# A change to a kernel

A Trainium2 kernel in raw Bass. Each change is traced through the code before it is run; then its result is given, and at the end why.

## The inputs

From the reference program:

~~~python
D_MODEL = 1024
BATCH = 1
SEQ = 512
DEPTH = 2
DEC_BATCH = 1
DEC_SEQ = 64
PAST_LEN = 256
CHUNK = 64
EPS = 1e-6
ROPE_THETA = 10000.0
D_FF = 2816
NEG = -1e30
MLP_CHUNK = 128
A_GROUPS = 4
A_GDIM = 64
A_WIDTH = A_GROUPS * A_GDIM
B_HEADS = 8
B_KV_HEADS = 2
B_HEAD_DIM = 64
B_GROUP = B_HEADS // B_KV_HEADS
B_Q = B_HEADS * B_HEAD_DIM
B_KV = B_KV_HEADS * B_HEAD_DIM
WINDOW = 128
C_HEADS = 4
C_Q_LORA = 384
C_KV_LORA = 128
C_NOPE = 64
C_ROPE = 32
C_V = 64
MLA_Q_BLOCK = 128
SPLIT_SIZES = (A_WIDTH, A_WIDTH, B_Q, B_KV, B_KV, C_Q_LORA, C_KV_LORA, C_ROPE)
D_IN = sum(SPLIT_SIZES)
D_MIX = A_WIDTH + B_Q + C_HEADS * C_V
kernel_name = "hymba_chunk_stream_encoder_step"
_drawn_inputs = setup_inputs
def setup_inputs(seed: int = 0) -> dict:
    key = jax.random.key(seed)
    ks = iter(jax.random.split(key, 32))
    def nrm(shape, scale):
        return jax.random.normal(next(ks), shape, jnp.float32) * scale
    def gain(shape):
        return 1.0 + nrm(shape, 0.02)
    swa_c = min(WINDOW, PAST_LEN)
    return {
        "x_prompt": nrm((BATCH, SEQ, D_MODEL), 1.0),
        "x_sample": nrm((DEC_BATCH, DEC_SEQ, D_MODEL), 1.0),
        "cache_swa_k": nrm((DEPTH, DEC_BATCH, swa_c, B_KV_HEADS, B_HEAD_DIM), 1.0),
        "cache_swa_v": nrm((DEPTH, DEC_BATCH, swa_c, B_KV_HEADS, B_HEAD_DIM), 1.0),
        "cache_mla_ckv": nrm((DEPTH, DEC_BATCH, PAST_LEN, C_KV_LORA), 1.0),
        "cache_mla_kpe": nrm((DEPTH, DEC_BATCH, PAST_LEN, C_ROPE), 1.0),
        "norm_ffn1": gain((DEPTH, D_MODEL)),
        "w1_gate": nrm((DEPTH, D_MODEL, D_FF), D_MODEL ** -0.5),
        "w1_up": nrm((DEPTH, D_MODEL, D_FF), D_MODEL ** -0.5),
        "w1_down": nrm((DEPTH, D_FF, D_MODEL), D_FF ** -0.5),
        "norm_mix": gain((DEPTH, D_MODEL)),
        "w_in": nrm((DEPTH, D_MODEL, D_IN), D_MODEL ** -0.5),
        "cm_w_s": nrm((DEPTH, A_GROUPS, MLP_CHUNK, MLP_CHUNK), MLP_CHUNK ** -0.5),
        "cm_b": 1.0 + nrm((DEPTH, A_GROUPS, MLP_CHUNK), 0.1),
        "swa_sink": nrm((DEPTH, B_HEADS), 0.5),
        "mla_norm_q": gain((DEPTH, C_Q_LORA)),
        "mla_w_uq": nrm((DEPTH, C_Q_LORA, C_HEADS * (C_NOPE + C_ROPE)), C_Q_LORA ** -0.5),
        "mla_w_uk": nrm((DEPTH, C_HEADS, C_KV_LORA, C_NOPE), C_KV_LORA ** -0.5),
        "mla_w_uv": nrm((DEPTH, C_HEADS, C_KV_LORA, C_V), C_KV_LORA ** -0.5),
        "mla_norm_kv": gain((DEPTH, C_KV_LORA)),
        "w_out": nrm((DEPTH, D_MIX, D_MODEL), D_MIX ** -0.5),
        "norm_ffn2": gain((DEPTH, D_MODEL)),
        "w2_gate": nrm((DEPTH, D_MODEL, D_FF), D_MODEL ** -0.5),
        "w2_up": nrm((DEPTH, D_MODEL, D_FF), D_MODEL ** -0.5),
        "w2_down": nrm((DEPTH, D_FF, D_MODEL), D_FF ** -0.5),
        "norm_final": gain((D_MODEL,)),
    }
def setup_inputs(seed=0):
    import zlib
    import numpy as np
    out = dict(_drawn_inputs(seed))
    spreads = {}
    factors = {'norm_ffn1': 4.591,
     'swa_sink': 64.0,
     'mla_norm_q': 8.0,
     'mla_norm_kv': 2.875,
     'norm_ffn2': 5.832,
     'norm_final': 7.832,
     'cache_swa_k': 4.142,
     'cache_swa_v': 3.46,
     'cache_mla_ckv': 6.667,
     'cache_mla_kpe': 8.0,
     'cm_b': 4.206}
    for name, (base, spread) in spreads.items():
        noise = np.random.default_rng([zlib.crc32(name.encode()), seed]).standard_normal(out[name].shape)
        drawn = base * np.exp(spread * noise) if base else spread * noise
        out[name] = __import__('jax').numpy.asarray(drawn.astype(out[name].dtype))
    for name, factor in factors.items():
        out[name] = (out[name] * factor).astype(out[name].dtype)
    return out
~~~

## The kernel

This version passes the check below. Parts that the changes do not touch are left out, as marked.

~~~python
from contextlib import ExitStack
import concourse.bass as bass
import numpy as np
from concourse import mybir
F32 = mybir.dt.float32
F32R = mybir.dt.float32r
ACT = mybir.ActivationFunctionType
ALU = mybir.AluOpType
AX_X = mybir.AxisListType.X
P = 128
D_MODEL, D_FF, DEPTH = 1024, 2816, 2
SEQ, DEC = 512, 64
# ... lines 13 to 15 left out
KD = D_MODEL // P
KF = D_FF // P
# ... lines 18 to 32 left out
RAW, RING = 2, 4
SLOT = 8 * P
WIN = ["k", "v", "q0", "q1", "q2", "q3", "va0", "va1", "u0", "u1", "ckv", "cq0", "cq1", "cq2", "kpe", "qn"]
DOWN_SLOTS = 2 * KD
F1D = 0
ZIN = F1D + DOWN_SLOTS
AB = ZIN + len(WIN)
CC = AB + 6
F2D = CC + 2
SLOTS = F2D + DOWN_SLOTS
KEY_SLOT = ZIN + WIN.index("kpe")
assert all(x % RING == 0 for x in (F1D, ZIN, AB, F2D, SLOTS))
MP = KF // 2
SETS = 2 * MP
KP = KD // 2
PHASE = 7 * SETS
A11, A12, S1, S2, S3, S4, A22 = range(7)
# ... lines 50 to 52 left out
DOWN_K = 7
# ... lines 54 to 60 left out
def down_first(n):
    return (15, 15, 0, 0)[n] if n < 4 else (0, 15)[n % 2]
def down_tile_of(n):
    return n % 2 if n < 4 else n // 2
def down_unit(g, j):
    return ((0 if g % 2 else 4) + j) % 8
def down_set(ph, g):
    return 4 * ph + g
def seat(p):
    return p % 2 if p < 2 else 1 - p % 2
PRODUCTS = {A11: (B11, ALONE, None), A12: (B21, FIRST, 0), S1: (T1, SECOND, 0), S2: (T2, FIRST, 1),
            S3: (T3, SECOND, 1), S4: (B22, THIRD, 0), A22: (T4, THIRD, 1)}
# ... lines 73 to 77 left out
def set_number(layer, w, i, b):
    return layer * (2 * SETS) + (w * SETS + b) + 2 * i
def slot_dmas(s):
    if AB + 2 <= s < CC:
        return 2
    if ZIN <= s < AB:
        return {"q": 2, "kpe": 1 + KQ, "qn": KQ}.get(WIN[s - ZIN][:1] if WIN[s - ZIN][0] == "q" and WIN[s - ZIN] != "qn" else WIN[s - ZIN], 1)
    return 1
def slot_size(s):
    if F1D <= s < ZIN or F2D <= s < SLOTS:
        return DOWN_K * P
    if ZIN <= s < AB:
        return {"kpe": KD * C_ROPE + KQ * P, "qn": 2 * KQ * P}.get(WIN[s - ZIN], SLOT)
    return SLOT
def raw_from(s):
    return P if F1D <= s < ZIN or F2D <= s < SLOTS else 0
RAW_PER_LAYER = [sum(slot_dmas(s) for s in range(SLOTS) if s % RAW == r) for r in range(RAW)]
def raw_goal(layer, s, ahead):
    n = sum(slot_dmas(x) for x in range(s % RAW, s % SLOTS + 1, RAW))
    return (layer + s // SLOTS) * (16 * RAW_PER_LAYER[s % RAW]) + 16 * n + ahead * (16 // RAW)
# ... lines 98 to 111 left out
MIX = [t.partition("@")[0] for t in PLAN]
# ... lines 113 to 157 left out
SLOT_STEPS = {ZIN + n: [f"z:{z}"] for n, z in enumerate(WIN)}
SLOT_STEPS[ZIN + WIN.index("kpe")].append("qp")
SLOT_STEPS[ZIN + WIN.index("qn")] = ["qn:0", "qn:1"]
# ... lines 161 to 164 left out
for slots in (SLOT_ENDS, SLOT_STARTS):
    order = [slots[s] for s in MIX if s in slots]
    assert order == sorted(order) and len(order) == CC - ZIN
# ... lines 168 to 203 left out
def before_in_pair(step):
    at = MIX.index(step)
    return last_in_pair(MIX[:at], psum_pair(step))
# ... lines 207 to 252 left out
def build(nc, a, outs):
    ctx = ExitStack()
    with ctx:
        def at(name, shape, dtype, offset):
# ... lines 257 to 261 left out
        RING_BYTES = RING * SLOT * 4
        arena_len = ACT_BYTES + X_BYTES + TEMP_BYTES + RAW * SLOT * 4 + 2 * RING_BYTES
# ... lines 264 to 268 left out
        high0 = raw0 + RAW * SLOT * 4
        low0 = high0 + RING_BYTES
        raw = [at(f"raw{r}", [P, SLOT], F32, raw0 + r * SLOT * 4) for r in range(RAW)]
        wh = [at(f"w_high{r}", [P, SLOT], F32R, high0 + r * SLOT * 4) for r in range(RING)]
# ... lines 273 to 275 left out
        def raw_keys(s):
            return raw[s % RAW][:, 0:KD * C_ROPE].rearrange("p (k c) -> p k c", k=KD)
        wl = [at(f"w_low{r}", [P, SLOT], F32R, low0 + r * SLOT * 4) for r in range(RING)]
# ... lines 279 to 303 left out
        xh = at("x_high", [P, KD, NT], F32R, x0)
        xl = at("x_low", [P, KD, NT], F32R, x0 + KD * U)
        fh = at("hidden_high", [P, KF, NT], F32R, act0 + KF * U)
        fl = at("hidden_low", [P, KF, NT], F32R, act0)
        hid = at("hidden", [P, KF, NT], F32, act0)
        UNIT = 7 * HALF * 4
        unit_at = [x0, x0 + 2 * UNIT, act0 + 22 * U, act0 + 22 * U + 2 * UNIT]
        tr = [at(f"t_parts{g}", [P, 2, 2, 7, HALF], F32R, unit_at[2 * g]) for g in range(2)]
        tf = [at(f"t_full{g}", [P, 2, 2, 7, HALF], F32, unit_at[2 * g]) for g in range(2)]
        acc = [at(f"outputs{b}", [P, 8, HALF], F32, (act0 + 36 * U, x0 + 4 * UNIT)[b]) for b in range(2)]
        b12 = at("b12", [P, KP, 2, HALF], F32R, act0 + 9 * U)
        x_even = at("x_even", [P, KP, HALF], F32, act0 + 2 * U)
        x_odd = at("x_odd", [P, KP, 2, HALF], F32, act0 + 4 * U)
        set_raw = [at("set_raw0", [P, KP, 2, 2 * P], F32, raw0), at("set_raw1", [P, KP, 2, 2 * P], F32, act0 + 40 * U)]
        ch = at("chunk_high", [P, 8, KP, P], F32R, high0)
        cl = at("chunk_low", [P, 8, KP, P], F32R, low0)
        cf = at("chunk_sum", [P, 8, KP, P], F32, low0)
        td = at("down_parts", [P, 4, 2, 3, HALF], F32R, x0)
        tdf = at("down_full", [P, 4, 2, 3, HALF], F32, x0)
        down_raw = at("down_raw", [P, 4, 2, 2 * P], F32, x0 + 4 * 2 * 3 * HALF * 4)
        down_acc = at("down_sums", [P, 5, HALF], F32, x0 + 4 * 2 * 3 * HALF * 4 + 4 * 2 * 2 * P * 4)
        y_in = at("y_in", [P, KD, NT], F32, x0)
        cursor = [act0]
        def mix(name, shape, dtype=F32):
            t = at(name, shape, dtype, cursor[0])
# ... lines 329 to 342 left out
        cqh = at("cq_high", [P, KQ, NT], F32R, cq_at)
        cql = at("cq_low", [P, KQ, NT], F32R, cq_at + KQ * U)
# ... lines 345 to 348 left out
        ws = at("w_s", [P, A_GROUPS, P], F32, pT0_at)
        ck = at("cache_k", [P, P], F32, pT0_at + 3072)
        ckpe4 = at("cache_kpe4", [P, 2, 4, C_ROPE], F32, pT0_at + 4096)
# ... lines 352 to 369 left out
        work = at("work", [P, NT], F32, temp0)
        zr = [sq_tmp, at("z_swapped1", [P, NT], F32, temp0 + U)]
        squares = [at(f"square{m}", [P, NT], F32, act0 + (2 * KD + m) * U) for m in range(6)] + [sq_tmp, at("square7", [P, NT], F32, x0 + 4 * UNIT + 2 * HALF * 4)]
# ... lines 373 to 385 left out
        x_tok = at("x_tok", [P, 5, D_MODEL], F32, act0)
        g_rows = at("gain_rows", [LATE_ROW + N_GAINS - EARLY_ROWS, P], F32, act0 + 14 * U)
        y_tok = at("y_tok", [P, 5, D_MODEL], F32, act0)
# ... lines 389 to 392 left out
            return t.rearrange("p (a n) -> p a n", a=2)
        def flat(p):
            return ps[p][:, :, :].rearrange("p a n -> p (a n)")
        def sem(name):
            return ctx.enter_context(nc.semaphore(name))
        waits_passed = sem("waits_passed")
        raw_loaded = [sem(f"raw_loaded{r}") for r in range(RAW)]
        high_ready, low_ready, slot_used = sem("high_ready"), sem("low_ready"), sem("slot_used")
        key_high, key_low = sem("key_high"), sem("key_low")
        ident_in, consts_in, gain_rows_in = sem("ident_in"), sem("consts_in"), sem("gain_rows_in")
        late_rows_in = sem("late_gain_rows_in")
        x_in = [sem(f"x_in{f}") for f in range(4)]
        x_sample_in = sem("x_sample_in")
        first_in = sem("first_half_in")
        const_made, gains_T, gains_ready = sem("const_made"), sem("gains_transposed"), sem("gains_ready")
        xT_done = sem("xT_done")
        h_ready, xh_ready, x_ready = sem("h_ready"), sem("xh_ready"), sem("x_ready")
        sq_folded = sem("sq_folded")
        sq_made, sq_added = sem("sq_made"), sem("sq_added")
        sum_done, root_done, rms_ready = sem("sum_done"), sem("root_done"), sem("rms_ready")
        g_scaled, silu_done, prod_ready = sem("g_scaled"), sem("silu_done"), sem("prod_ready")
        set_in = [sem(f"set_in{b}") for b in range(2)]
        chunk_high, chunk_sum, chunk_used = sem("chunk_high"), sem("chunk_sum"), sem("chunk_used")
        low_by_dve, low_by_pool = sem("low_by_dve"), sem("low_by_pool")
        left_made, out_made = sem("left_made"), sem("out_made")
        b12_high, b12_ready = sem("b12_high"), sem("b12_ready")
        t_even, t_odd, t_sum = sem("t_even"), sem("t_odd"), sem("t_sum")
        t_high = [sem(f"t_high{n}") for n in range(4)]
        t_ready = [sem(f"t_ready{n}") for n in range(7)]
        fh_ready, f_ready = sem("hidden_high_ready"), sem("hidden_ready")
        c_part_done = sem("c_part_done")
        cleared = sem("sq_sum_cleared")
        pe_step, act_step, dve_step = sem("pe_step"), sem("act_step"), sem("dve_step")
        sign_made = sem("sign_made")
        mix_in, table_in, mix_stored = sem("mix_in"), sem("table_in"), sem("mix_stored")
        y_done, y_stored, y_scale = sem("y_done"), sem("y_stored"), sem("y_scale")
        rms_spread, scale_made = sem("rms_spread"), sem("scale_made")
        y_ready, out_scaled = sem("y_ready"), sem("out_scaled")
# ... lines 431 to 436 stand in the diff
        dt_sum, dt_high, dt_ready = sem("down_t_sum"), sem("down_t_high"), sem("down_t_ready")
        h_by_act, plain_low = sem("h_by_act"), sem("plain_low")
        def stand_alone(eng):
            eng.sem_inc(waits_passed, 1)
        def slot_done(eng, layer, s, ahead=0):
            eng.wait_ge(slot_used, layer * SLOTS + ahead + (RING + s + 1))
        def pe_did(eng, layer, name):
            if name in SLOT_ENDS:
                slot_done(eng, layer, SLOT_ENDS[name])
            else:
                eng.wait_ge(pe_step, layer * len(PE_STEPS) + (PE_STEPS.index(name) + 1))
        def act_did(eng, layer, name):
            eng.wait_ge(act_step, layer * len(ACT_STEPS) + (ACT_STEPS.index(name) + 1))
        def dve_did(eng, layer, name):
            eng.wait_ge(dve_step, layer * len(DVE_STEPS) + (DVE_STEPS.index(name) + 1))
        def updates(layer, phase):
            return KD + layer * (3 * KD) + KD * phase
        MIX_IN_FIRST = 16 * 17
        N_MIX_IN = MIX_IN_FIRST + 16 * 3
        N_STORES = 9
        block = ctx.enter_context(nc.Block())
        @block.sync
        def _(sp):
            sp.dma_start(ident[:, :], a["const"][0]).then_inc(ident_in, 16)
            def rows(name):
                return a[name].rearrange("l (m p) -> (l m) p", p=P)
            sp.dma_start(g_rows[0:EARLY_ROWS, :], rows("norm_ffn1")).then_inc(gain_rows_in, 16)
            sp.dma_start(x_tok[0:DEC, 4, :], a["x_sample"][0]).then_inc(x_sample_in, 16)
            late = LATE_ROW - EARLY_ROWS
            for row, name in ((G_MIX, "norm_mix"), (G_FFN2, "norm_ffn2"), (G_Q, "mla_norm_q"), (G_KV, "mla_norm_kv")):
                src = rows(name)
                sp.dma_start(g_rows[late + row:late + row + src.shape[0], :], src).then_inc(late_rows_in, 16)
            sp.dma_start(g_rows[late + 2 * KD:late + 3 * KD, :], a["norm_final"].rearrange("(m p) -> m p", p=P)).then_inc(late_rows_in, 16)
            def constants():
                sp.dma_start(mean_d[:, :], a["const"][3]).then_inc(consts_in, 16)
                sp.dma_start(rot64[:, :], a["const"][1]).then_inc(consts_in, 16)
                for r in (0, C_ROPE):
                    sp.dma_start(rep32[r:r + C_ROPE, :], a["const"][4, 0:C_ROPE]).then_inc(consts_in, 16)
            def into(s, layer, ahead, pairs):
                sp.wait_ge(low_ready, layer * SLOTS + ahead + (s + 1))
                stand_alone(sp)
                assert len(pairs) == slot_dmas(s)
                for dst, src in pairs:
                    sp.dma_start(dst, src).then_inc(raw_loaded[s % RAW], 16)
            def tiles(s, n, k0=0):
                return raw[s % RAW][:, k0 * P:(k0 + n) * P].rearrange("p (k c) -> p k c", c=P)
            def gate_up(layer, w, w_up, w_gate):
# ... lines 484 to 488 left out
                sp.wait_ge(low_ready, layer * SLOTS + ((F1D, F2D)[w] + RAW))
# ... lines 490 to 500 left out
                if w == 0:
                    sp.wait_ge(slot_used, layer * SLOTS + RING)
# ... lines 503 to 508 left out
                for b in range(2):
                    sp.wait_ge(low_by_pool, 2 * set_number(layer, w, 0, b) + 2)
                    load(1, b)
                with sp.Fori(2, MP) as i:
                    for b in range(2):
                        sp.wait_ge(low_by_dve, 5 * set_number(layer, w, i, b) - 5)
                        sp.wait_ge(low_by_pool, 2 * set_number(layer, w, i, b) - 2)
                        load(i, b)
                sp.wait_ge(low_by_dve, 5 * set_number(layer, w, MP - 1, 1))
                sp.wait_ge(low_by_pool, 2 * set_number(layer, w, MP - 1, 1))
                stand_alone(sp)
            def down(layer, base_slot, w, phase):
                def plain(n):
                    k0, m = down_first(n), down_tile_of(n)
                    src = w[layer, k0 * P:(k0 + DOWN_K) * P, m * P:(m + 1) * P].rearrange("(k p) n -> p k n", p=P)
                    into(base_slot + n, layer, 0, [(tiles(base_slot + n, DOWN_K, 1), src)])
                def block_set(g):
                    d = down_set(phase, g)
# ... lines 527 to 545 left out
            def w_in(layer, zs_):
# ... lines 547 to 550 left out
                for z in zs_:
                    s = ZIN + WIN.index(z)
# ... lines 553 to 557 left out
                    elif z in ("kpe", "qn"):
                        uq = a["mla_w_uq"][layer].rearrange("(k p) (h n) -> p k h n", p=P, n=C_NOPE + C_ROPE)
                        r = raw[s % RAW]
# ... lines 561 to 573 left out
            def mix_loads(layer):
                sp.wait_ge(slot_used, layer * SLOTS + (RING + ZIN))
# ... lines 576 to 613 left out
            def w_out(layer, part, n):
                w = a["w_out"][layer]
                def wide(s, k):
                    return raw[s % RAW][:, :].rearrange("p (k c) -> p k c", k=k)
# ... lines 618 to 637 left out
            def feed_mixing(layer):
                w_in(layer, WIN[:RING])
# ... lines 640 to 650 left out
            for layer in range(DEPTH):
                gate_up(layer, 0, a["w1_up"], a["w1_gate"])
                down(layer, F1D, a["w1_down"], 2 * layer)
                feed_mixing(layer)
                gate_up(layer, 1, a["w2_up"], a["w2_gate"])
                down(layer, F2D, a["w2_down"], 2 * layer + 1)
# ... lines 657 to 659 left out
                dst = outs[0][0, t0:t0 + n, :] if t < 4 else outs[1][0]
                sp.dma_start(dst, y_tok[0:n, t, :]).then_inc(y_stored, 16)
            sp.wait_ge(mix_stored, 16 * N_STORES * DEPTH)
            sp.wait_ge(y_stored, 16 * len(TILES))
        @block.gpsimd
        def _(pool):
            pool.sem_inc(low_ready, RAW)
            low_of = lambda s, n: dict(out=wl[s % RING][:, 0:n], in0=raw[s % RAW][:, raw_from(s):raw_from(s) + n],
                                       in1=wh[s % RING][:, 0:n].bitcast(F32), op=ALU.subtract)
            def low(layer, s, ahead):
                pool.wait_ge(high_ready, layer * SLOTS + ahead + (s + 1))
                if s == KEY_SLOT:
                    high, low = key_columns(wh[s % RING])
                    pool.wait_ge(key_high, layer + 1)
                    nc.gpsimd.tensor_tensor(out=low, in0=raw_keys(s), in1=high.bitcast(F32), op=ALU.subtract).then_inc(key_low, 1)
                    uq = slice(2 * KD * C_ROPE, 2 * KD * C_ROPE + KQ * P)
                    nc.gpsimd.tensor_tensor(out=wl[s % RING][:, uq], in0=raw[s % RAW][:, KD * C_ROPE:KD * C_ROPE + KQ * P],
                                            in1=wh[s % RING][:, uq].bitcast(F32), op=ALU.subtract).then_inc(low_ready, 1)
                    return
                nc.gpsimd.tensor_tensor(**low_of(s, slot_size(s))).then_inc(low_ready, 1)
            def chunk_lows(q, b):
                for j in (A11, A12):
                    pool.wait_ge(chunk_high, 7 * q + (j + 1))
                    nc.gpsimd.tensor_tensor(out=cl[:, j], in0=set_raw[b][:, :, int(j == A12), 0:P], in1=ch[:, j].bitcast(F32),
                                            op=ALU.subtract).then_inc(low_by_pool, 1)
            def plain_lows(layer, w, b):
                q = set_number(layer, w, 0, b)
                for n in range(2):
                    if b == 0 and n == 0:
                        pool.wait_ge(plain_low, 3 * plain_before(layer, w) + 1)
                        pool.sem_inc(low_by_pool, 1)
                        continue
                    if b == 1:
                        pool.wait_ge(plain_low, 3 * plain_before(layer, w) + n + 2)
                        pool.wait_ge(low_by_pool, 2 * q + n)
                        pool.sem_inc(low_by_pool, 1)
                        continue
                    pool.wait_ge(chunk_high, 7 * q + (3, 7)[n])
# ... lines 698 to 709 stand in the diff
                for s in range(ZIN, F2D):
                    low(layer, s, 0)
                ffn(layer, 1, F2D)
        @block.scalar
        def _(act):
            def high(layer, s, ahead=0):
# ... lines 716 to 721 stand in the diff
                                         ACT.Copy).then_inc(high_ready, 1)
                    return
                nc.scalar.activation(wh[s % RING][:, 0:n], raw[s % RAW][:, raw_from(s):raw_from(s) + n], ACT.Copy).then_inc(high_ready, 1)
            def gain_at(col):
                return gains[:, col:col + 1] if isinstance(col, int) else gains[:, bass.ds(col, 1)]
            def square(m, count):
                act.wait_ge(h_ready, count + (m + 1))
                nc.scalar.activation(squares[m][:, :], h[:, m, :], ACT.Square).then_inc(sq_made, 1)
            def square_in_turn(m, count, added):
                act.wait_ge(h_ready, count + (m + 1))
                act.wait_ge(sq_added, added + (m + 1))
                stand_alone(act)
                nc.scalar.activation(sq_tmp[:, :], h[:, m, :], ACT.Square).then_inc(sq_made, 1)
            def absorb(m, count, gain_col):
                act.wait_ge(h_ready, count + (m + 1))
                nc.scalar.activation(xh[:, m, :], h[:, m, :], ACT.Copy, scale=gain_at(gain_col + m)).then_inc(xh_ready, 1)
            def even(ph, p, count, gain_col):
                act.wait_ge(h_ready, count + (2 * p + 1))
                nc.scalar.activation(tf[p // 2][:, seat(p), 1, B11, :], h[:, 2 * p, 0:HALF], ACT.Copy, scale=gain_at(gain_col + 2 * p)).then_inc(t_even, 1)
                act.wait_ge(t_even, ph * KP + (p + 1))
                nc.scalar.activation(tr[p // 2][:, seat(p), 0, B11, :], tf[p // 2][:, seat(p), 1, B11, :], ACT.Copy).then_inc(t_high[0], 1)
            def even_combined(ph, p):
                act.wait_ge(t_sum, ph * (4 * KP) + (4 * p + 1))
                nc.scalar.activation(tr[p // 2][:, seat(p), 0, T1, :], tf[p // 2][:, seat(p), 1, T1, :], ACT.Copy).then_inc(t_high[2], 1)
            def odd(ph, p, count, gain_col):
                act.wait_ge(h_ready, count + (2 * p + 2))
                nc.scalar.activation(tf[p // 2][:, seat(p), 1, B21:T1, :], two(h[:, 2 * p + 1, :]), ACT.Copy, scale=gain_at(gain_col + 2 * p + 1)).then_inc(t_odd, 1)
                act.wait_ge(t_odd, ph * KP + (p + 1))
                nc.scalar.activation(tr[p // 2][:, seat(p), 0, B21:T1, :], tf[p // 2][:, seat(p), 1, B21:T1, :], ACT.Copy).then_inc(t_high[1], 1)
            def combined(ph, p):
                act.wait_ge(t_sum, ph * (4 * KP) + (4 * p + 4))
                nc.scalar.activation(tr[p // 2][:, seat(p), 0, T2:, :], tf[p // 2][:, seat(p), 1, T2:, :], ACT.Copy).then_inc(t_high[3], 1)
            def chunk(q, b, j):
                if j in (A11, A12, A22):
                    act.wait_ge(set_in[b], 8 * q + (16 - 8 * b))
                    src = set_raw[b][:, :, int(j != A11), P:] if j == A22 else set_raw[b][:, :, int(j != A11), 0:P]
                else:
                    act.wait_ge(chunk_sum, 4 * q + (j - S1 + 1))
# ... lines 760 to 767 left out
            def gate_up(layer, w, base_slot, slot_free):
# ... lines 769 to 774 left out
                def during(i, b):
                    q = set_number(layer, w, i, b)
                    opens = isinstance(i, int) and i == 0
                    last = isinstance(i, int) and i == MP - 1 and b == 1
                    def done(j):
                        act.wait_ge(chunk_used, 7 * q + (j + 1))
# ... lines 781 to 785 left out
                    if last:
                        for k in DOWN_ORDER[:4]:
                            split_hidden(ph, k)
                            if k == 17:
                                done(A12)
                                high(layer, base_slot)
                        done(S2)
                        high(layer, base_slot + 1)
                        done(S4)
                        high(layer, base_slot + 2)
                        done(A22)
# ... lines 797 to 799 left out
                        silu(MP - 1, 0)
                        silu(MP - 1, 1)
# ... lines 802 to 806 left out
                    done(A12)
                    chunk(q + 1, 1 - b, A12)
                    if opens and b == 0:
                        root(ph, ps[ALONE][:, 1, 0:QUARTER_T])
                    for j in (S1, S2, S3, S4):
                        chunk(q + 1, 1 - b, j)
                        if opens and b == 1 and j == S4:
                            keep_scale(ph, 0, ALONE, 0)
                    done(A22)
                    chunk(q + 1, 1 - b, A22)
# ... lines 817 to 821 left out
                with act.Fori(2, MP - 1) as i:
                    for b in range(2):
                        during(i, b)
                during(MP - 1, 0)
                during(MP - 1, 1)
# ... lines 827 to 843 left out
            def down_chunk(ph, g, j):
                n = down_set(ph, g)
                if j in (A11, A12, A22):
                    act.wait_ge(down_in, 16 * (n + 1))
                    src = down_raw[:, :, int(j != A11), P:] if j == A22 else down_raw[:, :, int(j != A11), 0:P]
# ... lines 849 to 852 left out
            def down(layer, w, base_slot, tail):
# ... lines 854 to 865 left out
                for j in range(7):
                    if j in (A11, S1, S3, A22):
                        slot_done(act, layer, base_slot + {A11: 2, S1: 3, S3: 4, A22: 5}[j])
                    down_chunk(ph, 0, j)
                for g in range(4):
                    n = down_set(ph, g)
                    def done(j):
                        act.wait_ge(d_used, 7 * n + (j + 1))
# ... lines 874 to 880 left out
                    done(A12)
                    high(layer, base_slot + 2 * g + 6)
                    done(S2)
                    high(layer, base_slot + 2 * g + 7)
                    if g == 3:
                        done(S4)
                        high(layer, base_slot + 14)
                        done(A22)
# ... lines 889 to 895 left out
                    done(S4)
                    down_chunk(ph, g + 1, A12)
                    done(A22)
                    down_chunk(ph, g + 1, S1)
                    down_chunk(ph, g + 1, S2)
                    if g and squared(layer, w):
                        down_square(layer, w, 2 * g - 1)
                    slot_done(act, layer, base_slot + 2 * g + 6)
                    down_chunk(ph, g + 1, S3)
                    down_chunk(ph, g + 1, S4)
                    slot_done(act, layer, base_slot + 2 * g + 7)
                    down_chunk(ph, g + 1, A22)
            def down_square(layer, w, m):
                square_in_turn(m, updates(layer, 2 * w), 2 * KD * layer + KD * w)
            def down_to_mixing(layer):
                def tail():
                    for m in range(KD):
# ... lines 913 to 915 left out
                        if m in (5, 6):
                            high(layer, ZIN + m - 5)
                down(layer, 0, F1D, tail)
            def down_to_gate_up(layer):
                count, ph, gain_col = updates(layer, 2), 2 * layer + 2, layer * KD + (G_FFN1 + KD)
                q = set_number(layer + 1, 0, 0, 0)
                def tail():
# ... lines 923 to 926 left out
                    def room(m):
                        if m == 5:
                            slot_done(act, layer, F2D + 14)
                    opening(ph, q, count, gain_col, room, lambda r: slot_done(act, layer, F2D + 12 + r))
                down(layer, 1, F2D, tail)
# ... lines 932 to 953 left out
            def plain_tiles(layer, w, gain_col, count, free):
                ph, q = 2 * layer + w, set_number(layer, w, 0, 0)
# ... lines 956 to 958 left out
                def keep_up(n):
                    act.wait_ge(chunk_used, 7 * q + (3, 7)[n])
# ... lines 961 to 985 left out
                chunk(q + 2, 0, A12)
                for j in (S1, S2):
                    chunk(q + 2, 0, j)
                for j in (S3, S4):
                    chunk(q + 2, 0, j)
                act.wait_ge(chunk_used, 7 * q + 14)
                chunk(q + 2, 0, A22)
            def mixing(layer):
# ... lines 994 to 1006 left out
                for step in MIX:
                    kind, arg = split(step)
                    p = PAIRS.get(step)
                    if kind == "w":
                        high(layer, ZIN + MSLOTS.index(arg))
# ... lines 1012 to 1136 left out
            for layer in range(DEPTH):
                gate_up(layer, 0, F1D, (lambda r: slot_done(act, layer - 1, F2D + 12 + r)) if layer else (lambda r: None))
# ... lines 1139 to 1141 left out
                opening(2 * layer + 1, set_number(layer, 1, 0, 0), updates(layer, 1), layer * KD + G_FFN2,
                        lambda m: None, lambda r: slot_done(act, layer, CC - 2 + r))
                gate_up(layer, 1, F2D, lambda r: slot_done(act, layer, CC - 2 + r))
# ... lines 1145 to 1171 left out
        def _(pe):
            pe.sem_inc(slot_used, RING)
# ... lines 1174 to 1183 left out
            def low_in(layer, s, ahead=0):
                pe.wait_ge(low_ready, layer * SLOTS + ahead + (s + 1 + RAW))
            def tile_w(s, k, off=0):
                c = slice(off + k * P, off + (k + 1) * P)
                return wh[s % RING][:, c], wl[s % RING][:, c]
# ... lines 1189 to 1194 left out
            def gate_up(layer, w, x_count):
                ph = 2 * layer + w
                def one_set(i, b):
                    q = set_number(layer, w, i, b)
# ... lines 1199 to 1201 left out
                    for j in range(7):
                        t, pair, half = PRODUCTS[j]
                        if j in (A11, A12):
                            pe.wait_ge(low_by_pool, 2 * q + {A11: 1, A12: 2}[j])
                        else:
                            pe.wait_ge(low_by_dve, 5 * q + {S1: 1, S2: 2, S3: 3, S4: 4, A22: 5}[j])
                        if opens and (b == 0 and j in (A11, A12, S1, S4)):
                            pe.wait_ge(h_ready, x_count + {A11: 5, A12: 6, S1: 7, S4: 8}[j])
                        if j == A11 and not opens:
                            pe.wait_ge(left_made, q - 1)
                        if j == A12 and after_plain:
                            pe.wait_ge(rms_spread, 2 * ph + 2)
                        if after_plain and j in (A12, S1, S4):
                            pe.wait_ge(*{A12: (left_made, q), S1: (g_scaled, ph * KF + 1), S4: (g_scaled, ph * KF + 2)}[j])
                        if j == A11 and opens and b == 1:
                            pe.wait_ge(root_done, 2 * ph + 2)
                        if not first and j in (A12, S1, S4):
                            pe.wait_ge(out_made, 4 * q - 4 + {A12: 1, S1: 3, S4: 4}[j])
# ... lines 1220 to 1226 left out
                        mm.then_inc(chunk_used, 1)
                        if first and j == S4:
                            mean_square()
                        if opens and b == 1 and j in (S4, A22):
                            spread_scale(int(j == A22))
# ... lines 1232 to 1259 left out
                def first_tiles():
                    for n, p in ((0, 0), (None, 6), (None, 7), (0, 1), (1, 0), (1, 1), (0, 2), (1, 2), (0, 3), (1, 3)):
# ... lines 1262 to 1273 left out
                        if p == KP - 1:
                            mm.then_inc(chunk_used, (3, 4)[n])
                def plain_tile(b, n):
                    q = set_number(layer, w, 0, b)
# ... lines 1278 to 1291 left out
                    mm.then_inc(chunk_used, (3, 4)[n])
# ... lines 1293 to 1307 left out
                pe.wait_ge(left_made, set_number(layer, w, 0, 0) + 2)
# ... lines 1309 to 1313 left out
                with pe.Fori(2, MP) as i:
# ... lines 1315 to 1318 left out
            def down(layer, w, base_slot, phase, between=None):
                ph = 2 * layer + w
                q = set_number(layer, w, MP - 1, 1)
# ... lines 1322 to 1327 left out
                def plain(m):
                    for n in range(2):
                        s = base_slot + 2 * m + n
                        low_in(layer, s)
                        k0 = down_first(2 * m + n)
                        release(product(DOWN_PAIR[m], [down_tile(s, i, k0 + i) for i in range(DOWN_K)], first=n == 0, last=n == 1))
                def plain_by_halves(m, between):
                    for half in range(2):
                        for n in range(2):
                            s = base_slot + 2 * m + n
                            low_in(layer, s)
                            for i in range(DOWN_K):
                                w_h, w_l, f_h, f_l = down_tile(s, i, down_first(2 * m + n) + i)
                                for k, (c, x) in enumerate(((w_h, f_h), (w_h, f_l), (w_l, f_h))):
                                    mm = nc.tensor.matmul(ps[DOWN_PAIR[m]][:, half, 0:HALF], c, x[:, half * HALF:(half + 1) * HALF],
                                                          start=n == 0 and i == 0 and k == 0, stop=n == 1 and i == DOWN_K - 1 and k == 2)
# ... lines 1344 to 1349 left out
                def block_set(g):
                    n = down_set(ph, g)
                    for j in range(7):
                        t, pair, half = PRODUCTS[j]
                        pe.wait_ge(d_low, 7 * n + j + 1)
                        if g == 0:
                            pe.wait_ge(dt_ready, 6 * ph + {B11: 1, B21: 2, T1: 3, T2: 4, T3: 5, B22: 2, T4: 6}[t])
                            if j in (A11, A12, S4):
                                pe.wait_ge(h_part, H_PARTS * ph + {A11: 1, A12: 2, S4: 3}[j])
                        elif j == A11:
                            pe.wait_ge(d_left, n)
                        elif j == A12:
# ... lines 1362 to 1367 left out
                        elif j == S4:
# ... lines 1369 to 1374 left out
                        mm.then_inc(d_used, 1)
# ... lines 1376 to 1389 left out
                for g in range(4):
                    block_set(g)
                    pe.wait_ge(d_out, 4 * down_set(ph, g) + 3)
                    plain(g + 3)
                pe.wait_ge(d_out, 4 * down_set(ph, 3) + 4)
# ... lines 1395 to 1398 left out
            def mixing(layer):
                s = ZIN
                for step in MIX:
# ... lines 1402 to 1414 left out
                    s = {"z": lambda: ZIN + WIN.index(arg), "qp": lambda: ZIN + WIN.index("kpe"), "qn": lambda: ZIN + WIN.index("qn"),
                         "A": lambda: AB + arg // 4, "B": lambda: AB + 2 + arg // 2}.get(kind, lambda: None)()
                    if kind == "z":
                        if step == "z:kpe":
                            pe.wait_ge(key_low, layer + 1)
                            for k in range(KD):
                                both = wh[s % RING][:, 2 * k * C_ROPE:2 * (k + 1) * C_ROPE]
# ... lines 1422 to 1607 left out
            for layer in range(DEPTH):
                gate_up(layer, 0, updates(layer, -1))
                down(layer, 0, F1D, 0)
# ... lines 1611 to 1613 left out
                down(layer, 1, F2D, 2, early_tokens if layer + 1 == DEPTH else None)
# ... lines 1615 to 1639 left out
        def _(dve):
# ... lines 1641 to 1667 left out
            def block_first(ph, g, count):
                n = down_set(ph, g)
# ... lines 1670 to 1674 left out
                dve.wait_ge(d_used, 7 * n + S2 + 1)
# ... lines 1676 to 1678 left out
            def block_second(ph, g):
                n = down_set(ph, g)
                c11, u4, u2, u3, c22 = range(5)
                dve.wait_ge(d_used, 7 * n + S3 + 1)
# ... lines 1683 to 1687 left out
            def block_third(ph, g):
                n = down_set(ph, g)
                c11, u4, u2, u3, c22 = range(5)
                dve.wait_ge(d_used, 7 * n + A22 + 1)
# ... lines 1692 to 1704 left out
            def down_combine(ph, g, j):
                n = down_set(ph, g)
                dve.wait_ge(down_in, 16 * (n + 1))
                u = {k: down_unit(g, k) for k in (S1, S2, S3, S4)}
# ... lines 1709 to 1711 left out
                elif j == S2:
                    dve.wait_ge(d_sum, 4 * n + 1)
                    ins = nc.vector.tensor_tensor(cf[:, u[S2]], cf[:, u[S1]], blk(0, 0), ALU.subtract)
                elif j == S3:
                    ins = nc.vector.tensor_tensor(cf[:, u[S3]], blk(0, 1), blk(0, 0), ALU.subtract)
                else:
                    dve.wait_ge(d_sum, 4 * n + 2)
                    ins = nc.vector.tensor_tensor(cf[:, u[S4]], blk(1, 0), cf[:, u[S2]], ALU.subtract)
                ins.then_inc(d_sum, 1)
            def down_low(ph, g, j):
                n, u = down_set(ph, g), down_unit(g, j)
                dve.wait_ge(d_high, 7 * n + (j + 1))
                if j in (S1, S2):
                    dve.wait_ge(d_sum, 4 * n + {S1: 2, S2: 4}[j])
                src = {A11: down_raw[:, :, 0, 0:P], A12: down_raw[:, :, 1, 0:P], A22: down_raw[:, :, 1, P:]}.get(j, cf[:, u])
# ... lines 1727 to 1767 left out
            def combine(q, b, j):
# ... lines 1769 to 1771 left out
                elif j == S2:
                    dve.wait_ge(chunk_sum, 4 * q + 1)
                    ins = nc.vector.tensor_tensor(cf[:, S2], cf[:, S1], block(b, 0, 0), ALU.subtract)
                elif j == S3:
                    ins = nc.vector.tensor_tensor(cf[:, S3], block(b, 0, 1), block(b, 0, 0), ALU.subtract)
                else:
                    dve.wait_ge(chunk_sum, 4 * q + 2)
                    ins = nc.vector.tensor_tensor(cf[:, S4], block(b, 1, 0), cf[:, S2], ALU.subtract)
                ins.then_inc(chunk_sum, 1)
            def chunk_low(q, b, j):
                dve.wait_ge(chunk_high, 7 * q + (j + 1))
                if j in (S1, S2):
                    dve.wait_ge(chunk_sum, 4 * q + {S1: 2, S2: 4}[j])
                src = block(b, 1, 1) if j == A22 else cf[:, j]
# ... lines 1786 to 1813 left out
            def gate_up(layer, w, base_slot):
# ... lines 1815 to 1837 left out
                def during(i, b):
                    q = set_number(layer, w, i, b)
                    opens = isinstance(i, int) and i == 0
                    first = opens and b == 0
                    last = isinstance(i, int) and i == MP - 1 and b == 1
                    finish = b == 0 and not opens
                    def done(j):
                        dve.wait_ge(chunk_used, 7 * q + (j + 1))
                    after_plain = isinstance(i, int) and i == 1 and b == 0
                    if not first and not after_plain:
                        dve.wait_ge(chunk_used, 7 * q)
# ... lines 1849 to 1864 left out
                    done(S2)
# ... lines 1866 to 1869 left out
                    if not last:
                        combine(q + 1, 1 - b, S2)
# ... lines 1872 to 1880 left out
                    if last:
                        low_for_pool(layer, base_slot + 1)
                        done(A22)
# ... lines 1884 to 1894 left out
                    done(S4)
                    combine(q + 1, 1 - b, S4)
                    chunk_low(q + 1, 1 - b, S2)
                    chunk_low(q + 1, 1 - b, S3)
                    chunk_low(q + 1, 1 - b, S4)
                    chunk_low(q + 1, 1 - b, A22)
# ... lines 1901 to 1903 left out
                def plain_tiles():
                    q, gain_col, count = set_number(layer, w, 0, 0), layer * KD + (G_FFN1, G_FFN2)[w], updates(layer, (-1, 1)[w])
                    dve.sem_inc(low_by_dve, 10)
                    dve.sem_inc(chunk_sum, 8)
                    dve.sem_inc(out_made, 8)
                    for n in range(KP):
                        fold_square(count, n)
                    for g in (0, 2):
                        for p in (g, g + 1):
                            even_sum(ph, p, count, gain_col, x_even[:, p, :])
                            odd_sums(ph, p, gain_col, (x_odd[:, p, 0, :], x_odd[:, p, 1, :]))
                            if g == 0:
                                plain_chunk_low(q + 1, 1, p)
                        for t in (T1, T2, T3, T4):
                            t_low_of_two(ph, g, t)
                        if g == 0:
                            make_scale(ph)
                    dve.wait_ge(chunk_used, 7 * q + 3)
                    dve.wait_ge(chunk_used, 7 * q + 7)
                    combine(q + 2, 0, S1)
                    combine(q + 2, 0, S2)
                    chunk_low(q + 2, 0, S1)
                    for n in range(2):
                        dve.wait_ge(chunk_used, 7 * q + (10, 14)[n])
                        if n == 0:
                            dve.wait_ge(rms_spread, 2 * ph + 2)
                        nc.vector.tensor_tensor(acc[1][:, 2 * n:2 * n + 2, :], halves(2 + n), two(rms[:, :]), ALU.mult).then_inc(g_scaled, 1)
                        if n == 0:
                            combine(q + 2, 0, S3)
                            combine(q + 2, 0, S4)
                            chunk_low(q + 2, 0, S2)
                            chunk_low(q + 2, 0, S3)
                            chunk_low(q + 2, 0, S4)
                        else:
                            chunk_low(q + 2, 0, A22)
                plain_tiles()
                during(1, 0)
                during(1, 1)
                with dve.Fori(2, MP - 1) as i:
                    for b in range(2):
                        during(i, b)
# ... lines 1945 to 1952 stand in the diff
                def plain_out(m):
                    slot_done(dve, layer, base_slot + (2 * m + 1 if m else 0))
                    add_down(ph, m, count)
                def square_of(m):
                    add_square(count + m, 2 * KD * layer + KD * w + m)
                for k in DOWN_ORDER[7:]:
                    hidden_low(ph, k)
                low_for_pool(layer, base_slot + 3)
                block_sum(ph, T1)
                block_sum(ph, T3)
                block_sum(ph, T2)
                block_sum(ph, T4)
                block_low(ph, B11)
                low_for_pool(layer, base_slot + 4)
                plain_out(0)
                for t in (B21, T1):
                    block_low(ph, t)
                low_for_pool(layer, base_slot + 5)
                plain_out(1)
                block_low(ph, T2)
                down_low(ph, 0, A11)
                down_low(ph, 0, A12)
                down_combine(ph, 0, S1)
                down_combine(ph, 0, S2)
                down_low(ph, 0, S1)
                block_low(ph, T3)
                slot_done(dve, layer, base_slot + 4)
                down_combine(ph, 0, S3)
                down_combine(ph, 0, S4)
                down_low(ph, 0, S2)
                block_low(ph, T4)
                down_low(ph, 0, S3)
                down_low(ph, 0, S4)
                plain_out(2)
                down_low(ph, 0, A22)
                for g in range(4):
                    low_for_pool(layer, base_slot + 2 * g + 6)
                    block_first(ph, g, count)
# ... lines 1991 to 1998 left out
                    down_low(ph, g + 1, A12)
# ... lines 2000 to 2002 left out
                    down_combine(ph, g + 1, S2)
                    down_low(ph, g + 1, S1)
                    slot_done(dve, layer, base_slot + 2 * g + 6)
                    down_combine(ph, g + 1, S3)
                    down_combine(ph, g + 1, S4)
                    down_low(ph, g + 1, S2)
                    down_low(ph, g + 1, S3)
                    down_low(ph, g + 1, S4)
# ... lines 2011 to 2013 left out
                    down_low(ph, g + 1, A22)
# ... lines 2015 to 2019 left out
            def down_to_mixing(layer):
# ... lines 2021 to 2032 left out
                down(layer, 0, F1D, tail)
            def down_to_gate_up(layer):
                count, ph, gain_col = updates(layer, 2), 2 * layer + 2, layer * KD + (G_FFN1 + KD)
                q = set_number(layer + 1, 0, 0, 0)
                def tail(plain_out, square_of):
# ... lines 2038 to 2046 left out
                    dve.sem_inc(sq_added, KD)
# ... lines 2048 to 2051 left out
                down(layer, 1, F2D, tail)
# ... lines 2053 to 2255 left out
            dve.sem_inc(sq_added, 1)
            dve.wait_ge(const_made, 3)
            def arrive(m):
                if m % 2 == 0:
# ... lines 2260 to 2262 left out
                    dve.sem_inc(h_ready, 1)
# ... lines 2264 to 2267 left out
            for layer in range(DEPTH):
                gate_up(layer, 0, F1D)
# ... lines 2270 to 2272 left out
                def mixed(m):
                    if m == 0:
                        dve_did(dve, layer, DVE_STEPS[-1])
                    if m % 4 == 3:
                        slot_done(dve, layer, CC + m // 4)
# ... lines 2278 to 2280 left out
                opening(2 * layer + 1, set_number(layer, 1, 0, 0), plain_before(layer, 1), layer * KD + G_FFN2, mixed)
                gate_up(layer, 1, F2D)
                down_to_gate_up(layer)
            last, ph = updates(DEPTH, 0), 2 * DEPTH - 1
            def last_update(half):
                part, m = slice(half * HALF, (half + 1) * HALF), KD - 1
                scratch = down_acc[:, half, :]
                if half:
                    slot_done(dve, DEPTH - 1, F2D + DOWN_SLOTS - 1)
# ... lines 2290 to 2316 left out
_INS = ["x_prompt", "x_sample", "cache_swa_k", "cache_swa_v", "cache_mla_ckv", "cache_mla_kpe",
        "norm_ffn1", "w1_gate", "w1_up", "w1_down", "norm_mix", "w_in", "cm_w_s", "cm_b", "swa_sink",
        "mla_norm_q", "mla_w_uq", "mla_w_uk", "mla_w_uv", "mla_norm_kv", "w_out",
        "norm_ffn2", "w2_gate", "w2_up", "w2_down", "norm_final"]
# ... lines 2321 to 2363 left out
~~~

## The check

Each version is built for the chip and then run in the instruction-level simulator with its race detector on. The run must end, and the outputs must be finite and agree with the reference within bounds. A version can fail by a data race, a semaphore race, a deadlock, NaN or inf, wrong values, a read of memory that it has not written, or a refusal by the build. The simulator fills memory that was never written with NaN and refuses most reads of bytes that still belong to an earlier tile.

## Change 1, to the kernel above

~~~diff
--- before.py
+++ after.py
@@ -431,6 +431,7 @@
         y_left, y_right = sem("y_left"), sem("y_right")
         last_half, last_h = sem("last_tile_half"), sem("last_h_half")
         down_in = sem("down_in")
+        cast_in = [sem(f"down_slot_high_in{r}") for r in range(2)]
         d_high, d_sum, d_used = sem("down_chunk_high"), sem("down_chunk_sum"), sem("down_chunk_used")
         d_low = sem("down_chunk_low")
         d_left, d_out, d_scaled, h_part = sem("down_left"), sem("down_out"), sem("down_scaled"), sem("h_part")
@@ -698,12 +699,32 @@
                     js = slice(4 * b + 2 * n, 4 * b + 2 * n + 2)
                     src = set_raw[b][:, :, :, n * P:(n + 1) * P].rearrange("p q e c -> p e q c")
                     nc.gpsimd.tensor_tensor(out=cl[:, js], in0=src, in1=ch[:, js].bitcast(F32), op=ALU.subtract).then_inc(low_by_pool, 1)
+            def down_highs(layer, w, d):
+                weights = a[("w1_down", "w2_down")[w]][layer]
+                for n in range(DOWN_SLOTS):
+                    k0, m, s = down_first(n), down_tile_of(n), d + n
+                    slot_done(pool, layer, s - RING)
+                    if n < 3:
+                        pool.wait_ge(chunk_used, 7 * set_number(layer, w, MP - 1, 1) + (2, 4, 6)[n])
+                    elif n == 3:
+                        pool.wait_ge(chunk_used, 7 * set_number(layer, w, MP - 1, 1) + 7)
+                    elif n in (6, 10, 14):
+                        pass
+                    for g in range(4):
+                        if n in (2 * g + 6, 2 * g + 7):
+                            pool.wait_ge(d_used, 7 * down_set(2 * layer + w, g) + (A12 if n == 2 * g + 6 else S2) + 1)
+                    if n in (14, 15):
+                        pool.wait_ge(d_used, 7 * down_set(2 * layer + w, 3) + (S4 if n == 14 else A22) + 1)
+                    pool.sem_inc(waits_passed, 1)
+                    src = weights[k0 * P:(k0 + DOWN_K) * P, m * P:(m + 1) * P].rearrange("(k p) n -> p k n", p=P)
+                    nc.gpsimd.dma_start(wh[s % RING][:, 0:DOWN_K * P].rearrange("p (k c) -> p k c", c=P), src).then_inc(cast_in[n % 2], 16)
             def ffn(layer, w, d):
                 for b in range(2):
                     plain_lows(layer, w, b)
                 with pool.Fori(1, MP) as i:
                     for b in range(2):
                         chunk_lows(set_number(layer, w, i, b), b)
+                down_highs(layer, w, d)
                 pool.wait_ge(low_ready, layer * SLOTS + (d + RAW + DOWN_SLOTS))
             for layer in range(DEPTH):
                 ffn(layer, 0, F1D)
@@ -716,6 +737,9 @@
                 act.wait_ge(raw_loaded[s % RAW], raw_goal(layer, s, ahead))
                 act.wait_ge(slot_used, layer * SLOTS + ahead + (s + 1))
                 n = slot_size(s % SLOTS)
+                if raw_from(s):
+                    act.sem_inc(high_ready, 1)
+                    return
                 if s == KEY_SLOT:
                     nc.scalar.activation(key_columns(wh[s % RING])[0], raw_keys(s), ACT.Copy).then_inc(key_high, 1)
                     nc.scalar.activation(wh[s % RING][:, 2 * KD * C_ROPE:2 * KD * C_ROPE + KQ * P], raw[s % RAW][:, KD * C_ROPE:KD * C_ROPE + KQ * P],
@@ -1945,8 +1969,10 @@
                 during(MP - 1, 0)
                 during(MP - 1, 1)
             def low_for_pool(layer, s):
-                dve.wait_ge(high_ready, layer * SLOTS + (s + 1))
                 n = slot_size(s)
+                at, ph = (s - F1D, 2 * layer) if s < ZIN else (s - F2D, 2 * layer + 1)
+                dve.wait_ge(raw_loaded[s % RAW], raw_goal(layer, s, 0))
+                dve.wait_ge(cast_in[at % 2], 16 * (ph * KD + at // 2 + 1))
                 nc.vector.tensor_tensor(wl[s % RING][:, 0:n], raw[s % RAW][:, raw_from(s):raw_from(s) + n], wh[s % RING][:, 0:n].bitcast(F32), ALU.subtract).then_inc(low_ready, 1)
             def down(layer, w, base_slot, tail):
                 ph, count = 2 * layer + w, updates(layer, 2 * w)
~~~

### Trace

1. The diff, in order:
   - Hunk 1 adds two semaphores, `cast_in[0]` and `cast_in[1]`.
   - Hunk 2 adds `down_highs` on Pool. It issues 16 DMAs per FFN from `w1_down`/`w2_down` in DRAM (F32) into `wh[s % 4][:, 0:896]` (F32R), each incrementing `cast_in[n % 2]` by 16. It waits on `slot_used`, `chunk_used` and `d_used`, and is called from `ffn` before the last `low_ready` wait.
   - Hunk 3 changes ACT's `high`: for down slots the ACTIVATE that wrote `wh` becomes `act.sem_inc(high_ready, 1)`.
   - Hunk 4 changes DVE's `low_for_pool`: the `high_ready` wait becomes waits on `raw_loaded[s % RAW]` and `cast_in[at % 2]`. The subtraction is unchanged.

2. Operands of the new DMA. `wh` is F32R and the weights are F32. The Trainium skill's DMA page says a float32r destination always casts, and that a cast belongs to the GpSimd-issued path. The issuer is `nc.gpsimd`, so engine and memory are legal. Shapes: `weights[k0*P:(k0+7)*P, m*P:(m+1)*P]` becomes `[128, 7, 128]`, and the destination is 896 columns viewed as `[128, 7, 128]`. The largest row is (15+7)*128 = 2816 = `D_FF`, in bounds. The largest m is 15//2 = 7, so columns end at 1024, also in bounds. The tile matches the one `plain(n)` loads into `raw` at column 128, which is `raw_from(s) = P`. The low is `raw - wh` over the same 896 columns.

3. Is `wh` free when each DMA writes it? `ch` lies at `high0`, with 2048 bytes per product, and a slot is 4096 bytes, so slot r covers units 2r and 2r+1.
   - n=0 overwrites A11 and A12 and waits for `chunk_used` +2.
   - n=1 overwrites S1 and S2 and waits for +4. n=2 overwrites S3 and S4 and waits for +6. n=3 overwrites A22 and waits for +7.
   - PE waits for each product's low before using it, so the low-makers' reads of `ch` are behind those counts.
   Each of these four has its last chunk reader closed.

4. Later DMAs, against `down_unit`. Even g puts A11..A22 in units 4,5,6,7,0,1,2; odd g puts them in 0..6.
   - n=6 writes units 4,5 after `d_used` A12 of g=0. n=7 writes 6,7 after S2.
   - n=8 writes 0,1 after g=1's A12, which is behind g=0's S3 and S4 in those units. n=9 writes 2,3 after g=1's S2.
   - n=12 and n=13 repeat this for g=3. n=14 writes 4,5 after g=3's S4 (unit 5), and n=15 writes 6,7 after A22 (unit 6).
   - n=4 and n=5 wait for slots 0 and 1 through `slot_done(pool, layer, s - RING)`, that is `slot_used >= layer*SLOTS + s + 1` with the initial 4 included. ACT's `down_chunk` of S3 and A22 waits for slots 4 and 5 to be used, hence comes after these DMAs.
   No overwrite of live weights appears here.

5. Does `high_ready` still count properly? ACT makes one increment per slot, by `sem_inc` for slots 0..15 and by ACTIVATE for 16 onward. Pool's first remaining wait is for slot 16 and asks for 17. The sixteen sequencer increments precede it, and the seventeenth comes with the ACTIVATE. At F2D the `sem_inc` could run ahead of an unfinished ACTIVATE only if that one were still open. ACT's `chunk_used` waits on the last set stand between, and that set follows the whole mixing phase. The sum holds.

6. Does `raw` stay safe? SP's `into` waits for `low_ready` s+1, meaning the low of slot s-2 is finished. ACT no longer reads `raw` for these slots, and DVE waits for `raw_goal` itself. For a down slot, DVE is thus the only reader, and its increment gates the next load.

7. Can Pool block the kernel? n=0..3 need only products of the last gate/up set. n=4 and 5 need slots 0 and 1 used. n=6 needs g=0's A12, whose set precedes `plain(3)` on slots 6 and 7. n=15 needs g=3's A22, which comes before `plain(6)` with slots 12 and 13 having been fed before it: slot 12's DMA needs g=3's A12, and `plain(6)` comes after `block_set(3)`. That order has no cycle in the printed lines. PE's handling of slots 0 to 5 is left out.

8. Now the completion count. For ph=0, DVE waits for slot 0 on `cast_in[0] >= 16`, for slot 2 on `>= 32`, for slot 4 on `>= 48`; slots 1, 3, 5 do the same on `cast_in[1]`. These thresholds are exact only if DMA n has landed before DMA n+2 can add to the same semaphore. The DMA page says each of the 16 engines posts its own +1, that nothing orders DMAs across engines, and that two in flight on one semaphore can let a wait pass before the earlier one has landed.

9. Is DMA 0 known to be finished when DMA 2 is issued? Between them Pool executes `slot_done` for slots -3 and -2 (`slot_used >= 2` and `>= 3` at layer 0, true from the initial 4), then `chunk_used` +4 and +6. None waits on `cast_in`. The `chunk_used` counts come from PE on set q = `set_number(..., MP-1, 1)`. Its products wait for `low_by_dve`, for `left_made` and for `out_made` up to 4q. By their numbering these concern this set's weights and the set before; no printed line ties one to slot 0's `low_for_pool`. Lines 1849 to 1864 are left out, so the exact place of that call is not visible. From the shown waits, DMA 0 and DMA 2 may both be in flight, and `cast_in[0] >= 16` can be met by 15 increments of DMA 0 plus one of DMA 2.

10. Could a later slot be protected where this pair is not? DMA 4 requires slot 0 used. PE uses slot 0 after `low_in` of slot 0, which asks for `low_ready` of that slot only. The printed lines do not show whether slot 2's cast must have landed before DMA 4 adds to `cast_in[0]`: PE's handling of slots 0 to 5 is left out. DMA 5 against DMA 3 is as open on `cast_in[1]`. From n=6 on, the `d_used` waits put DMA n after the PE use of slot n-2: set g=0 comes after slots 4 and 5. So the fault is confined to the first six slots of each FFN.

11. Does the other DVE wait close it? `raw_loaded` counts SP's load of the same tile into `raw`, a different DMA on a different queue, and says nothing of `wh`. For these slots `high_ready` no longer proves anything about `wh`, and DVE no longer waits for it. Issuing all casts from Pool does not help, as queue order is not completion order.

12. Weighing. The operands, the reuse of `wh`, the `raw` buffer and the wait graph hold as printed. The wait that different increments can meet appears in the first FFN at slots 0 and 2; whether it does again at 2 and 4 depends on left-out lines. With usual timing DMA 0 lands long before DMA 2 starts, so values would probably be right; the ordering analysis of the detector is what should object. The forecast is a semaphore race on `cast_in`. The remaining doubt is a left-out wait, or a detector that takes one Pool queue as ordered.

Verdict before the run: it fails with a semaphore race (chance of passing: 27 in 100).

### Result

The version failed with a semaphore race.

~~~text
SemaphoreRace: Pool (I-966) increments semaphore 182:down_slot_high_in0 from 16 to 32 and is not ordered after DVE (I-15646)'s wait for it >= 16, which can be met by Pool (I-958) (incremented it to 16) and also by this update: on hardware the wait may pass after either.
~~~

## Trying a fix

Step 9 found this fault: on `cast_in[0]` (semaphore 182), DVE's wait for 16 may be met by I-958 or by Pool's later I-966. Pool must wait for each earlier cast's full count before issuing the next on that semaphore, which also closes step 10's pairs.

~~~diff
--- before.py
+++ after.py
@@ -705,4 +705,6 @@
                     k0, m, s = down_first(n), down_tile_of(n), d + n
                     slot_done(pool, layer, s - RING)
+                    if n > 1:
+                        pool.wait_ge(cast_in[n % 2], 16 * ((2 * layer + w) * KD + n // 2))
                     if n < 3:
                         pool.wait_ge(chunk_used, 7 * set_number(layer, w, MP - 1, 1) + (2, 4, 6)[n])
~~~

Each cast from n=2 on is issued after all increments that DVE counts for slot n-2, so it cannot stand in for them. For n=0 and n=1 of a later FFN, the closing `low_ready` wait in `ffn` already covers the casts before. The new wait needs only an issued DMA to finish, so it adds no cycle. The remaining risks are a buffer overlap in left-out lines and the rounding of the DMA's cast. Chance of passing: 82 in 100.

The patched version passed the check.

The run confirms that the added `cast_in` wait cures the race and that no second fault shows; the patched version was not run on a chip. It gives up the overlap of casts n-2 and n, and keeps DMA highs on Pool. "Pool must wait for each earlier cast's full count" is too strict: ordering the next cast after DVE's wait would also serve. The patch covers all pairs within an FFN.

## Why change 1 failed

On a semaphore that only DMAs raise, an increment that a `wait_ge` did not count is safe only when ordered after the wait or after the increments it counted; the rule stands in the tools' source. The Trainium skill's DMA page gives the hardware side: each of 16 engines posts its own +1. Before the change, DVE waited on `high_ready`, raised once by ACT's in-order ACTIVATE for each slot. A chip could subtract and multiply stale `wh` bytes, so it is exposed too; that was not run.

The trace in hindsight. The forecast was right. Steps 8 and 9 decided it, and the message confirms their pair and threshold.

Step 5 is false where it says "by ACTIVATE for 16 onward": slots 40 to 55 are the second FFN's down slots and take the `sem_inc` too. The count is still one per slot.

Step 10 is false where it says "From n=6 on, the `d_used` waits put DMA n after the PE use of slot n-2", so its "confined to the first six slots" does not follow. DMAs 14 and 15 wait for S4 and A22 of g=3, while slots 12 and 13 are used in `plain(6)`, which follows `block_set(3)`. Its claim that g=0 comes after slots 4 and 5 rests on left-out lines. Whether 14 and 15 also race depends on unseen waits; the patched version covers them, since its wait applies to every n above 1.

Step 9 had left-out DVE lines; the message settles that they do not order the pair. The pass of the patched version settles the doubts about operands and deadlock in the check; for `wh` reuse it shows only that the order holds with the extra `cast_in` wait in place.

To carry over. When DMAs share a completion semaphore with rising thresholds, check for each threshold that every DMA it does not count is issued, directly or through other engines, after the DMAs it counts have fully landed, or after the consumer's wait for it; waits that only free the destination buffer do not show it.
